# A change to a kernel

A Trainium2 kernel in Tile. Each change is traced through the code before it is run; then its result is given, and at the end why.

## The inputs

From the reference program:

~~~python
D_MODEL = 1024
BATCH = 1
SEQ = 256
DEPTH = 2
HEAD_DIM = 64
A_HEADS = 6
A_KV_HEADS = 2
B_HEADS = 6
C_HEADS = 4
C_KV_HEADS = 2
MIX_WIDTH = HEAD_DIM * (A_HEADS + B_HEADS + C_HEADS)
PROJ_WIDTHS = (A_HEADS * HEAD_DIM, A_KV_HEADS * HEAD_DIM, A_KV_HEADS * HEAD_DIM,
               B_HEADS * HEAD_DIM, B_HEADS * HEAD_DIM, B_HEADS * HEAD_DIM,
               C_HEADS * HEAD_DIM, C_KV_HEADS * HEAD_DIM, C_KV_HEADS * HEAD_DIM)
PROJ_WIDTH = sum(PROJ_WIDTHS)
ROPE_THETA = 10000.0
GRID_W = 64
Q_BLOCK = 128
DILATED_PATTERNS = ((128, 1), (512, 4), (2048, 16))
LOCAL_HALF_WINDOW = 128
LOCAL_BLOCK = 128
PEER_HEADS = 8
N_KEYS = 128
N_EXPERTS = N_KEYS * N_KEYS
PEER_TOPK = 16
PEER_DK = 128
PEER_CHUNK = 128
NORM_EPS = 1e-6
NEG_INF = -1e30
ATTN_SCALE = HEAD_DIM ** -0.5
kernel_name = "hybrid_parallel_heads_peer_encoder"
_drawn_inputs = setup_inputs
def setup_inputs(seed: int = 0) -> dict:
    key = jax.random.key(seed)
    ks = jax.random.split(key, 12)
    f32 = jnp.float32
    nrm = lambda k, shape: jax.random.normal(k, shape, dtype=f32)
    return {
        "x": nrm(ks[0], (BATCH, SEQ, D_MODEL)),
        "attn_norm": 1.0 + 0.02 * nrm(ks[1], (DEPTH, D_MODEL)),
        "w_in": nrm(ks[2], (DEPTH, D_MODEL, PROJ_WIDTH)) * D_MODEL ** -0.5,
        "qk_gain": 1.0 + 0.02 * nrm(ks[3], (DEPTH, 3, 2, HEAD_DIM)),
        "sink_logits": 0.5 * nrm(ks[4], (DEPTH, C_HEADS)),
        "out_norm": 1.0 + 0.02 * nrm(ks[5], (DEPTH, MIX_WIDTH)),
        "w_out": nrm(ks[6], (DEPTH, MIX_WIDTH, D_MODEL)) * MIX_WIDTH ** -0.5,
        "ffn_norm": 1.0 + 0.02 * nrm(ks[7], (DEPTH, D_MODEL)),
        "peer_wq": nrm(ks[8], (DEPTH, D_MODEL, PEER_HEADS * PEER_DK)) * D_MODEL ** -0.5,
        "peer_keys": nrm(ks[9], (DEPTH, PEER_HEADS, 2, N_KEYS, PEER_DK // 2)) * (PEER_DK // 2) ** -0.5,
        "peer_u": nrm(ks[10], (DEPTH, N_EXPERTS, D_MODEL)) * D_MODEL ** -0.5,
        "peer_v": nrm(ks[11], (DEPTH, N_EXPERTS, D_MODEL)) * PEER_HEADS ** -0.5,
    }
def setup_inputs(seed=0):
    import zlib
    import numpy as np
    out = dict(_drawn_inputs(seed))
    spreads = {}
    factors = {'sink_logits': 8.0}
    for name, (base, spread) in spreads.items():
        noise = np.random.default_rng([zlib.crc32(name.encode()), seed]).standard_normal(out[name].shape)
        drawn = base * np.exp(spread * noise) if base else spread * noise
        out[name] = __import__('jax').numpy.asarray(drawn.astype(out[name].dtype))
    for name, factor in factors.items():
        out[name] = (out[name] * factor).astype(out[name].dtype)
    return out
~~~

## The kernel

This version passes the check below. Parts that the changes do not touch are left out, as marked.

~~~python
import math
from contextlib import ExitStack
import concourse.bass as bass
import concourse.tile as tile
from concourse import mybir
from concourse._compat import with_exitstack
F32 = mybir.dt.float32
I32 = mybir.dt.int32
BF = mybir.dt.bfloat16
U32 = mybir.dt.uint32
AF = mybir.ActivationFunctionType
OP = mybir.AluOpType
# ... lines 13 to 22 stand in the diff
C_ID = 0
C_IO = 128
C_BB = 144
C_BC = 656
C_TAB = 1168
C_END = 1680
class Meter:
    def __init__(self, engine, base, column):
        self.engine, self.base, self.column, self.spent = engine, base, column, 0.0
    def __getattr__(self, name):
        f = getattr(self.engine, name)
        def issue(*args, **kw):
            n = 0
            for a in (*args, *kw.values()):
                shape = getattr(a, "shape", None)
                if shape is not None:
                    n = max(n, math.prod(shape[1:]))
            self.spent += self.base + self.column * n
            return f(*args, **kw)
# ... lines 42 to 50 stand in the diff
    cp = ctx.enter_context(tc.tile_pool(name="cp", bufs=1))
# ... lines 52 to 58 stand in the diff
    def slab(name):
        return wp.tile([128, 2048], F32, tag="w8", name=name)
    def bank(tag, name):
        return pa.tile([128, 512], F32, tag=tag, name=name)
# ... lines 63 to 85 stand in the diff
        for i in tiles:
            t = slab(f"{name}{l}_{i}")
            for z in range(parts):
                cs = slice(z * (2048 // parts), (z + 1) * (2048 // parts))
                nc.sync.dma_start(t[:, cs], src[l, i, :, cs])
            dst.setdefault(l, []).append(t)
    def w_kv(l, k, c0, n):
        if n == 256:
            return WKV[l][2].rearrange("p (k c) -> p k c", k=8)[:, k, :]
        i = (0 if c0 == 0 else 3) + k // 4
        return WKV[l][i].rearrange("p (k c) -> p k c", k=4)[:, k % 4, :]
    def w_qi(l, k, c):
        return WQI[l][2 * c + k // 4].rearrange("p (k c) -> p k c", k=4)[:, k % 4, :]
    def w_o(l, m, z):
# ... lines 100 to 126 stand in the diff
        h = sp.tile([128, n], F32, tag="rs_h", name=f"{name}_h")
        r = sp.tile([128, n], F32, tag=tag, name=f"{name}_r")
        dve.tensor_scalar(t, a.bitcast(I32), 1, None, OP.logical_shift_right)
        dve.tensor_scalar(h, a, -0.5, None, OP.mult)
        dve.tensor_scalar(t, t, -1.0, float(0x5F3759DF), OP.mult, OP.add)
        src = t.bitcast(F32)
        for _ in range(3):
            if n == 1:
                dve.scalar_tensor_tensor(out=w, in0=src, scalar=h[:, 0:1], in1=src, op0=OP.mult, op1=OP.mult)
            else:
                dve.tensor_tensor(out=w, in0=src, in1=src, op=OP.mult)
                dve.tensor_tensor(out=w, in0=w, in1=h, op=OP.mult)
            dve.scalar_tensor_tensor(out=r, in0=w, scalar=1.5, in1=src, op0=OP.add, op1=OP.mult)
            src = r
        return r
    def rms_of(src, name, tag="rs_r"):
        sq = big(f"{name}_sq")
        ss = sp.tile([128, 2], F32, tag="ss", name=f"{name}_ss")
# ... lines 145 to 159 stand in the diff
    def norm_h(l, b):
        h = big(f"hT{l}{b}")
        HT[l, b] = h.rearrange("p (k t) -> p k t", k=8)
        def ev(j0, m, p):
# ... lines 164 to 172 stand in the diff
        t2 = big(f"{name}_t2")
        a1 = t1[:, :nh * 64].rearrange("p (h d) -> p h d", d=64)
# ... lines 175 to 192 stand in the diff
                for z in range(2):
# ... lines 194 to 202 stand in the diff
    def proj_kv(l, b, pieces=KCH):
        if (l, b) not in KRAW:
# ... lines 205 to 255 stand in the diff
        if p < 6:
            return 1, [(2 * (p - 3) + s, 2 + 2 * (p - 3) + s) for s in range(2)]
        return 2, [(p - 6 + 2 * s, 8 + s) for s in range(2)]
    KTILE = [0, 0, 0, 1, 2, 3, 4, 4]
    H2, H2T = {}, {}
    GROUPS = ((0, 3), (3, 6), (6, 8))
# ... lines 262 to 272 stand in the diff
                pr = 2 * g + i
                for s in range(2):
                    pe.matmul(SC[g][s][:, i * 256:(i + 1) * 256], QT[s * 64:(s + 1) * 64, pr, :],
                                     KT[s * 64:(s + 1) * 64, KTILE[pr], :], start=True, stop=True)
        def softmax(g):
            P = PR[g] = big(f"P{l}{b}{g}").rearrange("p (j k) -> p j k", j=4)
            m = sp.tile([128, 4], F32, tag="am", name=f"m{l}{b}{g}")
            nm = sp.tile([128, 4], F32, tag="anm", name=f"nm{l}{b}{g}")
            ls = sp.tile([128, 4], F32, tag="als", name=f"l{l}{b}{g}")
            src = {}
            for i in range(2):
                kind, _ = pair_info(2 * g + i)
                for s in range(2):
                    j = 2 * i + s
                    sv = SC[g][s][:, i * 256:(i + 1) * 256]
# ... lines 288 to 298 left out
            dve.tensor_scalar(nm, m, -1.0, None, OP.mult)
            for j in range(4):
                nc.scalar.activation(P[:, j, :], src[j], AF.Exp, bias=nm[:, j:j + 1], scale=1.0,
                                     accum_out=ls[:, j:j + 1])
            es = None
            if g == 3:
                es = sp.tile([128, 4], F32, tag="aes", name=f"es{l}{b}")
                dve.tensor_tensor(out=es, in0=SK, in1=nm, op=OP.add)
                nc.scalar.activation(es, es, AF.Exp)
            SM[g] = ls, es
        def divide(g):
            P = PR[g]
            ls, es = SM[g]
# ... lines 312 to 326 stand in the diff
            hds = []
            for i in range(2):
                kind, hd = pair_info(2 * g + i)
                hds += [(h % 2, 3 * kind + h // 2, vh, 2 * i + s) for s, (h, vh) in enumerate(hd)]
            lo = [a for a in hds if a[0] == 0]
            hi = [a for a in hds if a[0] == 1]
            for pair in zip(lo, hi):
                for t in range(2):
                    for o, mt, vh, j in pair:
# ... lines 336 to 342 stand in the diff
                if a >= e:
                    continue
                src = mix[a // 4][:, a % 4:a % 4 + e - a, :]
                dve.tensor_tensor(out=mT[:, a:e, :], in0=src,
# ... lines 347 to 445 stand in the diff
        EF[l, b] = sp.tile([128, 128], F32, tag="ef", name=f"ef{l}{b}", bufs=1)
        GATE[l, b] = sp.tile([128, 8, 16], F32, tag="gate", name=f"gate{l}{b}")
# ... lines 448 to 487 stand in the diff
        pos = sp.tile([128, 2, 16], U32, tag="rpos", name=f"rpos{nm}")[:, :n]
        FX = {}
        for hh in range(n):
            yield from top16(*[(val[:, p, hh, :], idx[:, p, hh, :], sS[:, p, hh * 128:(hh + 1) * 128], scr[:, p, :])
                               for p in range(2)])
            FX[hh] = sp.tile([128, 2, 16, 16], BF, tag="fx", name=f"fx{nm}{hh}")
            for p in range(2):
                nc.scalar.activation(FX[hh][:, p], idx[:, p, hh, :].unsqueeze(2).to_broadcast([128, 16, 16]),
                                     AF.Copy, scale=128.0 if p == 0 else 1.0)
            c = sp.tile([128, 112], F32, tag="rc", name=f"rc{nm}{hh}")
            dve.tensor_tensor(out=c[:, :64].rearrange("p (a b) -> p a b", a=4),
                                    in0=val[:, 0, hh, 0:4].unsqueeze(2).to_broadcast([128, 4, 16]),
                                    in1=val[:, 1, hh, :].unsqueeze(1).to_broadcast([128, 4, 16]), op=OP.add)
# ... lines 501 to 507 stand in the diff
        aw = sp.tile([128, 2, 16], F32, tag="aw", name=f"aw{nm}")[:, :n]
        ab = sp.tile([128, 2, 2, 16], BF, tag="ab", name=f"ab{nm}")[:, :, :n]
# ... lines 510 to 551 stand in the diff
        t = ROW[l, b, s] = slab(f"uv{l}{b}{s}")
        nc.gpsimd.indirect_dma_start(out=t, out_offset=None, in_=uv_rows[l],
                                     in_offset=bass.IndirectOffsetOnAxis(ap=EI[l, b, s // 16][:, s % 16:s % 16 + 1], axis=0))
    def dots(l, b, s):
        t = ROW[l, b, s]
        nc.vector.scalar_tensor_tensor(out=t[:, :1024], in0=t[:, :1024], scalar=1.0, in1=H2[l, b], op0=OP.mult,
# ... lines 558 to 576 stand in the diff
            dve.tensor_tensor(out=xs, in0=xs, in1=ACC[l, b][z], op=OP.add)
            if l == L - 1:
                nc.sync.dma_start(out[b * 128:(b + 1) * 128, z * 512:(z + 1) * 512], xs)
# ... lines 580 to 607 stand in the diff
    nc.sync.dma_start(GA, gains[0])
# ... lines 609 to 697 stand in the diff
    p = np.arange(128)
    con = np.zeros((128, C_END), np.float32)
# ... lines 700 to 704 left out
    tab = np.zeros((128, 2, 4, 64), np.float32)
# ... lines 706 to 731 left out
def kernel(x, attn_norm, w_in, qk_gain, sink_logits, out_norm, w_out, ffn_norm, peer_wq, peer_keys,
# ... lines 733 to 736 left out
    A = [np.asarray(t) for t in (x, attn_norm, w_in, qk_gain, sink_logits, out_norm, w_out, ffn_norm,
                                 peer_wq, peer_keys, peer_u, peer_v)]
    x, attn_norm, w_in, qk_gain, sink_logits, out_norm, w_out, ffn_norm, peer_wq, peer_keys, peer_u, peer_v = A
    L = w_in.shape[0]
# ... lines 741 to 748 left out
    wkv = np.concatenate([ka, kb, kc, va, vb, vc], axis=2)
    wkv = np.concatenate([slabs(wkv[:, :, :512], 512, 4), slabs(wkv[:, :, 512:768], 256, 8),
                          slabs(wkv[:, :, 768:], 512, 4)], axis=1)
    wqi = slabs(np.concatenate([heads(qa, [0, 3, 1, 4, 2, 5]), qb, heads(qc, [0, 2, 1, 3])], axis=2), 512, 4)
    uv = [np.concatenate([peer_u[l], peer_v[l]], axis=1) for l in range(2)]
    keys = peer_keys.transpose(0, 2, 4, 1, 3).reshape(L, 128, 8, 128)
    gains = np.concatenate([attn_norm.reshape(L, 8, 128).transpose(0, 2, 1),
                            out_norm.reshape(L, 8, 128).transpose(0, 2, 1),
                            ffn_norm.reshape(L, 8, 128).transpose(0, 2, 1)], axis=2)
    e = np.arange(64)
    swA, sw1 = e ^ 16, e ^ 32
    g = qk_gain.reshape(L, 6, 64)
    gs = np.concatenate([g[:, 0:2][:, :, swA], g[:, 2:][:, :, sw1]], axis=1)
    qkg = np.concatenate([g, gs], axis=1).reshape(L, 768)
# ... lines 763 to 769 stand in the diff
    for name, a in arrays.items():
        a = np.ascontiguousarray(a)
        feeds[f"in_{name}_dram"] = a
        args.append(nc.dram_tensor(f"in_{name}_dram", a.shape, mybir.dt.from_np(a.dtype), kind="ExternalInput").ap())
    args.append(nc.dram_tensor("out_0_dram", (256, 1024), F32, kind="ExternalOutput").ap())
# ... lines 775 to 778 left out
~~~

## The check

Each version is built for the chip and then run in the instruction-level simulator with its race detector on. The run must end, and the outputs must be finite and agree with the reference within bounds. A version can fail by a data race, a semaphore race, a deadlock, NaN or inf, wrong values, a read of memory that it has not written, or a refusal by the build. The simulator fills memory that was never written with NaN and refuses most reads of bytes that still belong to an earlier tile. Tile gives a tile its slot at its first write; tiles of one tag take their slots in the order in which the code first writes them, while other ready work may be reordered; a deadlock over slots is found when the kernel is built. The race detector takes semaphore waits and drains, with what follows from them, as order. Queue order serves between TensorE's matmuls and transposes, except in the row-tile case below; on another engine it does not order a compute instruction's write after an earlier compute instruction's read, whatever the distance. It also counts as data races, when nothing orders them, two engines on one PSUM bank and 32-partition quadrant, reads included; two matmuls from different row tiles of one tiling mode into one bank and quadrant; and two Pool instructions in which different Q7 cores both read or both write the same 16 partitions, the cores being counted from each operand's start partition. A wait on an engine's compute instruction covers its earlier compute instructions. Most reads of SBUF or PSUM bytes last written under another tensor's name are refused, padding included.

## Change 1, to the kernel above

~~~diff
--- before.py
+++ after.py
@@ -13,10 +13,12 @@
 AX = mybir.AxisListType
 PSUM = bass.MemoryType.PSUM
 NEG = -3.0e38
-N8 = 15
-DVE_SHARE = 1.15
-PE_SHARE = 0.72
-N4 = 9
+N8 = 16
+N4 = 10
+NPS = 6
+DVE_SHARE = 1.0
+PE_SHARE = 0.75
+AHEAD = 11
 EPS = 1e-6
 NKV = 1280
 NK = 640
@@ -42,9 +44,9 @@
         return issue
 @with_exitstack
 def tile_trunk(ctx: ExitStack, tc: tile.TileContext, x, wkv, wq_in, w_out, wq, keys, uv0, uv1,
-               cons, qkg, sinks, gains, ffn_gain, out):
+               cons, qkg, sinks, gains, out):
     nc = tc.nc
-    dve = Meter(nc.vector, 0.09, 1 / 960)
+    dve = Meter(nc.vector, 0.15, 1 / 960)
     pe = Meter(nc.tensor, 0.0, 4 / 2400)
     L = wkv.shape[0]
     ctx.enter_context(tc.manual_schedule())
@@ -52,7 +54,7 @@
     wp = ctx.enter_context(tc.tile_pool(name="wp", bufs=N8))
     t4 = ctx.enter_context(tc.tile_pool(name="t4", bufs=N4))
     sp = ctx.enter_context(tc.tile_pool(name="sp", bufs=2))
-    pp = ctx.enter_context(tc.tile_pool(name="pp", bufs=4, space=PSUM))
+    pp = ctx.enter_context(tc.tile_pool(name="pp", bufs=NPS, space=PSUM))
     pa = ctx.enter_context(tc.tile_pool(name="pa", bufs=1, space=PSUM))
     def big(name):
         return t4.tile([128, 1024], F32, tag="t4", name=name)
@@ -63,23 +65,20 @@
     def ps(name):
         return pp.tile([128, 512], F32, tag="ps", name=name)
     X = cp.tile([128, 2, 1024], F32, name="X")
-    CON = cp.tile([128, C_END - C_BB], F32, name="CON")
+    CON = cp.tile([128, C_TAB - C_BB], F32, name="CON")
     CI = cp.tile([128, C_BB], F32, name="CI")
     ident = CI[:, C_ID:C_ID + 128]
     iota = CI[:, C_IO:C_IO + 16]
     biasB = CON[:, 0:512].rearrange("p (b k) -> p b k", b=2)
     biasC = CON[:, 512:1024].rearrange("p (b k) -> p b k", b=2)
-    tab = CON[:, 1024:1536].rearrange("p (b t d) -> p b t d", b=2, t=4)
     iox = cp.tile([128, 16, 16], BF, name="iox")
     ones = cp.tile([128, 1], F32, name="ones")
     dve.memset(ones, 1.0)
     KT = cp.tile([128, 5, 256], F32, name="KT")
     V = cp.tile([128, 2, NK], F32, name="V")
     KEYS = cp.tile([128, 8, 128], F32, name="KEYS")
-    FG = cp.tile([128, 1024], F32, name="FG")
     GA = cp.tile([128, 24], F32, name="GA")
     SK = cp.tile([128, 4], F32, name="SK")
-    RT = cp.tile([128, 2, 2, 6, 64], F32, name="RT")
     QT = cp.tile([128, 8, 128], F32, name="QT")
     WKV, WQI, WO, WQ = {}, {}, {}, {}
     def load(src, dst, l, name, tiles, parts=1):
@@ -100,27 +99,37 @@
         return WO[l][m // 2].rearrange("p (m c) -> p m c", m=2)[:, m % 2, z * 512:(z + 1) * 512]
     def w_q(l, k, h):
         return WQ[l][h // 2].rearrange("p (k c) -> p k c", k=8)[:, k, (h % 2) * 128:(h % 2) * 128 + 128]
-    QG = {}
+    QG, TAB, RT = {}, {}, {}
     def load_small(l):
         if l:
             nc.sync.dma_start(GA, gains[l])
         g = QG[l] = big(f"qkg{l}")
         nc.sync.dma_start(g[:, :768], qkg[l].partition_broadcast(128))
+        t = big(f"tab{l}")
+        nc.sync.dma_start(t[:, :512], cons[:, C_TAB:])
+        TAB[l] = t[:, :512].rearrange("p (b t d) -> p b t d", b=2, t=4)
     def load_late(l):
         nc.sync.dma_start(KEYS, keys[l])
         nc.sync.dma_start(SK, sinks[l].partition_broadcast(128))
-        nc.sync.dma_start(FG, ffn_gain[l].partition_broadcast(128))
     def rope_tables(l):
         gv = QG[l][:, :768].rearrange("p (w s d) -> p w s d", w=2, s=6)
         for b in range(2):
+            t = big(f"rt{l}{b}")
+            r = RT[l, b] = t[:, :768].rearrange("p (w s d) -> p w s d", w=2, s=6)
             for m in range(3):
                 for w in range(2):
                     t = 2 * (m > 0) + w
                     dve.tensor_tensor(
-                        out=RT[:, b, w, 2 * m:2 * m + 2, :], in0=gv[:, w, 2 * m:2 * m + 2, :],
-                        in1=tab[:, b, t:t + 1, :].to_broadcast([128, 2, 64]), op=OP.mult)
-                    dve.tensor_scalar(RT[:, b, w, 2 * m, :], RT[:, b, w, 2 * m, :],
-                                            0.125, None, OP.mult)
+                        out=r[:, w, 2 * m:2 * m + 2, :], in0=gv[:, w, 2 * m:2 * m + 2, :],
+                        in1=TAB[l][:, b, t:t + 1, :].to_broadcast([128, 2, 64]), op=OP.mult)
+                    dve.tensor_scalar(r[:, w, 2 * m, :], r[:, w, 2 * m, :], 0.125, None, OP.mult)
+    room = [NPS]
+    def take(n):
+        while room[0] < n:
+            yield 1
+        room[0] -= n
+    def give(n):
+        room[0] += n
     def rsqrt(a, n, name, tag="rs_r"):
         t = sp.tile([128, n], I32, tag="rs_i", name=f"{name}_i")
         w = sp.tile([128, n], F32, tag="rs_w", name=f"{name}_w")
@@ -145,15 +154,19 @@
         for z in range(2):
             nc.scalar.activation(sq[:, z * 512:(z + 1) * 512], src[:, z * 512:(z + 1) * 512], AF.Square,
                                  scale=1.0 / 32, accum_out=ss[:, z:z + 1])
+        yield 1
         dve.tensor_scalar(ss[:, 0:1], ss[:, 0:1], ss[:, 1:2], EPS, OP.add, OP.add)
         return rsqrt(ss[:, 0:1], 1, name, tag)
     def transposes(src, n, dst_evac, name):
         for j0 in range(0, n, 4):
             m = min(4, n - j0)
+            yield from take(1)
             p = ps(f"{name}_{j0}")
             for j in range(m):
                 pe.transpose(p[:, j * 128:(j + 1) * 128],
                                     src[:, (j0 + j) * 128:(j0 + j + 1) * 128], ident)
+            yield 2
+            give(1)
             dst_evac(j0, m, p[:, :m * 128].rearrange("p (j t) -> p j t", t=128))
     HT = {}
     RH = {}
@@ -164,9 +177,10 @@
             dve.tensor_tensor(out=HT[l, b][:, j0:j0 + m, :], in0=p,
                                     in1=GA[:, j0:j0 + m].unsqueeze(2).to_broadcast([128, m, 128]),
                                     op=OP.mult)
-        transposes(X[:, b, :], 8, ev, f"hTp{l}{b}")
-        RH[l, b] = rms_of(X[:, b, :], f"h{l}{b}", f"rh{b}")
-    def qk_rope(raw, h0, nh, groups, b, name):
+        yield from transposes(X[:, b, :], 8, ev, f"hTp{l}{b}")
+        RH[l, b] = yield from rms_of(X[:, b, :], f"h{l}{b}", f"rh{b}")
+        yield 0
+    def qk_rope(raw, h0, nh, groups, rt, name):
         cs = slice(h0 * 64, (h0 + nh) * 64)
         rawv = raw[:, cs].rearrange("p (h d) -> p h d", d=64)
         t1 = big(f"{name}_t1")
@@ -175,18 +189,18 @@
         a2 = t2[:, :nh * 64].rearrange("p (h d) -> p h d", d=64)
         nc.scalar.activation(t1[:, :nh * 64], raw[:, cs], AF.Square, scale=0.125)
         ss = sp.tile([128, nh], F32, tag="qss", name=f"{name}_ss")
-        yield
+        yield 1
         dve.tensor_reduce(out=ss, in_=a1, axis=AX.X, op=OP.add)
         dve.tensor_scalar(ss, ss, EPS, None, OP.add)
-        yield
+        yield 0
         r = rsqrt(ss, nh, f"{name}_r")
-        yield
+        yield 0
         dve.tensor_tensor(out=rawv, in0=rawv, in1=r.unsqueeze(2).to_broadcast([128, nh, 64]),
                                 op=OP.mult)
-        yield
+        yield 0
         for f, n, s in groups:
             dve.tensor_tensor(out=a1[:, f:f + n, :], in0=rawv[:, f:f + n, :],
-                                    in1=RT[:, b, 0, s:s + 1, :].to_broadcast([128, n, 64]), op=OP.mult)
+                                    in1=rt[:, 0, s:s + 1, :].to_broadcast([128, n, 64]), op=OP.mult)
             q = 2 if s < 2 else 1
             e = 32 // q
             for c in range(q):
@@ -194,9 +208,9 @@
                     o = c * 32 + z * e
                     i = c * 32 + (1 - z) * e
                     dve.tensor_tensor(out=a2[:, f:f + n, o:o + e], in0=rawv[:, f:f + n, i:i + e],
-                                            in1=RT[:, b, 1, s:s + 1, o:o + e].to_broadcast([128, n, e]),
+                                            in1=rt[:, 1, s:s + 1, o:o + e].to_broadcast([128, n, e]),
                                             op=OP.mult)
-            yield
+            yield 0
         dve.tensor_tensor(out=rawv, in0=a1, in1=a2, op=OP.add)
     KRAW = {}
     KCH = ((0, 512), (512, 256), (768, 512))
@@ -205,51 +219,59 @@
             KRAW[l, b] = big(f"kraw{l}{b}")
         raw = KRAW[l, b]
         for c0, n in pieces:
+            yield from take(1)
             p = ps(f"pkv{l}{b}{c0}")
             for k in range(8):
                 pe.matmul(p[:, :n], HT[l, b][:, k, :], w_kv(l, k, c0, n), start=(k == 0), stop=(k == 7))
                 if k % 2 == 1:
-                    yield
+                    yield int(k == 7)
             r = RH[l, b][:, 0:1]
+            give(1)
             if c0 == 0:
                 nc.scalar.activation(raw[:, :512], p, AF.Copy, scale=r)
-                yield
-                yield from qk_rope(raw, 0, 8, ((0, 2, 1), (2, 6, 3)), b, f"kr{l}{b}")
+                yield from qk_rope(raw, 0, 8, ((0, 2, 1), (2, 6, 3)), RT[l, b], f"kr{l}{b}")
             elif c0 == 512:
                 nc.scalar.activation(raw[:, 512:640], p[:, :128], AF.Copy, scale=r)
                 nc.scalar.activation(V[:, b, :128], p[:, 128:256], AF.Copy, scale=r)
-                yield
-                yield from qk_rope(raw, 8, 2, ((0, 2, 5),), b, f"ks{l}{b}")
+                yield from qk_rope(raw, 8, 2, ((0, 2, 5),), RT[l, b], f"ks{l}{b}")
             else:
                 nc.scalar.activation(V[:, b, 128:], p, AF.Copy, scale=r)
-            yield
+            yield 0
     def keys_t(l, b, j0, j1):
+        yield from take(1)
         p = ps(f"kT{l}{b}{j0}")[:, :(j1 - j0) * 128]
         for j in range(j0, j1):
             pe.transpose(p[:, (j - j0) * 128:(j - j0 + 1) * 128],
                                 KRAW[l, b][:, j * 128:(j + 1) * 128], ident)
+        yield 1
+        give(1)
         nc.scalar.activation(KT[:, j0:j1, b * 128:(b + 1) * 128], p.rearrange("p (j t) -> p j t", t=128), AF.Copy)
     QRAW = {}
     def proj_q(l, b):
         raw = QRAW[l, b] = big(f"qraw{l}{b}")
         for c in range(2):
+            yield from take(1)
             p = ps(f"pq{l}{b}{c}")
             for k in range(8):
                 pe.matmul(p, HT[l, b][:, k, :], w_qi(l, k, c),
                                  start=(k == 0), stop=(k == 7))
-                if k == 7:
-                    nc.scalar.activation(raw[:, c * 512:(c + 1) * 512], p, AF.Copy, scale=RH[l, b][:, 0:1])
-                yield
+                yield int(k == 7)
+            give(1)
+            nc.scalar.activation(raw[:, c * 512:(c + 1) * 512], p, AF.Copy, scale=RH[l, b][:, 0:1])
     def rope_q(l, b):
         raw = QRAW[l, b]
-        yield from qk_rope(raw, 0, 16, ((0, 6, 0), (6, 6, 2), (12, 4, 4)), b, f"qr{l}{b}")
-        yield
+        yield from qk_rope(raw, 0, 16, ((0, 6, 0), (6, 6, 2), (12, 4, 4)), RT[l, b], f"qr{l}{b}")
+        yield 0
     def queries_t(l, b):
         raw = QRAW[l, b]
-        def ev(j0, m, p):
-            nc.scalar.activation(QT[:, j0:j0 + m, :], p, AF.Copy)
-        transposes(raw, 8, ev, f"qT{l}{b}")
-        yield
+        for j0 in (0, 4):
+            yield from take(1)
+            p = ps(f"qT{l}{b}{j0}")
+            for j in range(4):
+                pe.transpose(p[:, j * 128:(j + 1) * 128], raw[:, (j0 + j) * 128:(j0 + j + 1) * 128], ident)
+            yield 1
+            give(1)
+            nc.scalar.activation(QT[:, j0:j0 + 4, :], p.rearrange("p (j t) -> p j t", t=128), AF.Copy)
     def pair_info(p):
         if p < 3:
             return 0, [(p + 3 * s, s) for s in range(2)]
@@ -262,11 +284,14 @@
     RF = {}
     def attn(l, b, filler=None):
         idle = filler is not None
+        if not idle:
+            yield from take(2)
         mix = [(bank(f"acc{z}", f"mix{l}{b}{z}") if idle else ps(f"mix{l}{b}{z}")).rearrange("p (m q) -> p m q", m=4)
                for z in range(2)]
         mT = big(f"mT{l}{b}").rearrange("p (m q) -> p m q", m=8)
         sq = big(f"msq{l}{b}").rearrange("p (m q) -> p m q", m=8)
-        SC, PR, PTT, SM = {}, {}, {}, {}
+        SC, PR, PTT, SM, RAW, RM = {}, {}, {}, {}, {}, {}
+        put = set()
         def scores(g):
             SC[g] = [ps(f"sc{l}{b}{g}{s}") for s in range(2)]
             for i in range(2):
@@ -312,15 +337,21 @@
             if es is not None:
                 dve.tensor_tensor(out=ls, in0=ls, in1=es, op=OP.add)
             dve.reciprocal(ls, ls)
-            dve.tensor_tensor(out=P, in0=P, in1=ls.unsqueeze(2).to_broadcast([128, 4, 256]),
-                                    op=OP.mult)
+            if idle:
+                dve.tensor_tensor(out=P, in0=P, in1=ls.unsqueeze(2).to_broadcast([128, 4, 256]), op=OP.mult)
+            else:
+                for j in range(4):
+                    nc.scalar.activation(P[:, j, :], P[:, j, :], AF.Copy, scale=ls[:, j:j + 1])
         def values(g):
             P = PR[g]
             PT = big(f"PT{l}{b}{g}").rearrange("p (t j q) -> p t j q", t=2, j=4)
             for t in range(2):
+                yield from take(1)
                 p = ps(f"pt{l}{b}{g}{t}")
                 for j in range(4):
                     pe.transpose(p[:, j * 128:(j + 1) * 128], P[:, j, t * 128:(t + 1) * 128], ident)
+                yield 1
+                give(1)
                 nc.scalar.activation(PT[:, t, :, :], p.rearrange("p (j q) -> p j q", j=4), AF.Copy)
             PTT[g] = PT
         def pv(g):
@@ -336,7 +367,6 @@
                         pe.matmul(mix[mt // 4][o * 64:o * 64 + 64, mt % 4, :], V[:, t, vh * 64:(vh + 1) * 64],
                                          PTT[g][:, t, j, :], start=(t == 0), stop=(t == 1),
                                          skip_group_check=True)
-        RM = {}
         def leave(g):
             m0, m1 = GROUPS[g]
             for a, e in ((m0, min(m1, 4)), (max(m0, 4), m1)):
@@ -347,99 +377,118 @@
                                         in1=GA[:, 8 + a:8 + e].unsqueeze(2).to_broadcast([128, e - a, 128]),
                                         op=OP.mult)
                 nc.scalar.activation(sq[:, a:e, :], src, AF.Square)
+        def norm_sum(g):
+            m0, m1 = GROUPS[g]
+            yield from take(1)
+            t = ps(f"mss{l}{b}{g}")
+            for m in range(m0, m1):
+                pe.matmul(t[:, 0:1], sq[:, m, :], ones, start=(m == m0), stop=(m == m1 - 1))
+            yield 2
+            give(1)
+            ss = sp.tile([128, 1], F32, tag="mss", name=f"mssb{l}{b}{g}")
+            dve.tensor_scalar(ss, t[:, 0:1], 1.0 / (128 * (m1 - m0)), EPS, OP.mult, OP.add)
+            RM[g] = rsqrt(ss, 1, f"mr{l}{b}{g}")
+            yield 0
+        def add(g, z, p):
+            xs = X[:, b, z * 512:(z + 1) * 512]
+            dve.scalar_tensor_tensor(out=xs, in0=p, scalar=RM[g][:, 0:1], in1=xs, op0=OP.mult, op1=OP.add)
+        def product(g, z):
+            m0, m1 = GROUPS[g]
+            p = ps(f"wo{l}{b}{g}{z}")
+            for m in range(m0, m1):
+                pe.matmul(p, mT[:, m, :], w_o(l, m, z), start=(m == m0), stop=(m == m1 - 1))
+            return p
         def project(g):
-            m0, m1 = GROUPS[g]
-            if idle and g == 0:
-                pw = pa.tile([128, 1024], F32, tag="hm", name=f"wo{l}{b}{g}")
-                pz = [pw[:, 0:512], pw[:, 512:1024]]
-            else:
-                pz = [ps(f"wo{l}{b}{g}{z}") for z in range(2)]
-            def norm():
-                t = ps(f"mss{l}{b}{g}")
-                for m in range(m0, m1):
-                    pe.matmul(t[:, 0:1], sq[:, m, :], ones, start=(m == m0), stop=(m == m1 - 1))
-                ss = sp.tile([128, 1], F32, tag="mss", name=f"mssb{l}{b}{g}")
-                dve.tensor_scalar(ss, t[:, 0:1], 1.0 / (128 * (m1 - m0)), EPS, OP.mult, OP.add)
-                return rsqrt(ss, 1, f"mr{l}{b}{g}")
-            if g == 2:
-                r = norm()
+            yield from norm_sum(g)
             for z in range(2):
-                for m in range(m0, m1):
-                    pe.matmul(pz[z], mT[:, m, :], w_o(l, m, z),
-                                     start=(m == m0), stop=(m == m1 - 1))
-                if g < 2 and z == 0:
-                    r = norm()
-                yield
+                yield from take(1)
+                p = product(g, z)
+                yield 2
+                give(1)
+                add(g, z, p)
+                yield 0
+        def front(g):
+            while g > 1 and g - 2 not in put:
+                yield 1
+            yield from take(2)
+            scores(g)
+            yield 2
+            give(2)
+            softmax(g)
+            yield 2
+            divide(g)
+            yield 1
+            yield from values(g)
+        def back():
+            for g in range(4):
+                while g not in PTT:
+                    yield 1
+                pv(g)
+                put.add(g)
+                yield 2
+                if g:
+                    leave(g - 1)
+                    if g == 3:
+                        give(2)
+                    yield 1
+                    yield from project(g - 1)
+        def chain_idle():
+            scores(0)
+            softmax(0)
+            scores(1)
+            softmax(1)
+            divide(0)
+            steps(filler, 4)
+            rest(keys_t(l, 1, 4, 5))
+            rest(values(0))
+            scores(2)
+            divide(1)
+            softmax(2)
+            pv(0)
+            rest(values(1))
+            scores(3)
+            divide(2)
+            softmax(3)
+            pv(1)
+            rest(values(2))
+            leave(0)
+            divide(3)
+            p0 = [product(0, z) for z in range(2)]
+            rest(norm_sum(0))
             for z in range(2):
-                xs = X[:, b, z * 512:(z + 1) * 512]
-                dve.scalar_tensor_tensor(out=xs, in0=pz[z], scalar=r[:, 0:1], in1=xs,
-                                               op0=OP.mult, op1=OP.add)
-        def wait(n):
-            if idle:
-                steps(filler, n)
-        scores(0)
-        yield
-        softmax(0)
-        yield
-        scores(1)
-        yield
-        softmax(1)
-        yield
-        divide(0)
-        wait(4)
-        yield
+                add(0, z, p0[z])
+            pv(2)
+            rest(values(3))
+            leave(1)
+            p1 = [product(1, 0)]
+            rest(norm_sum(1))
+            pv(3)
+            leave(2)
+            p1.append(product(1, 1))
+            for z in range(2):
+                add(1, z, p1[z])
+            rest(norm_sum(2))
+            for z in range(2):
+                add(2, z, product(2, z))
         if idle:
-            keys_t(l, 1, 4, 5)
-        values(0)
-        scores(2)
-        yield
-        divide(1)
-        softmax(2)
-        yield
-        pv(0)
-        values(1)
-        scores(3)
-        yield
-        divide(2)
-        softmax(3)
-        yield
-        pv(1)
-        values(2)
-        yield
-        leave(0)
-        divide(3)
-        yield
-        yield from project(0)
-        pv(2)
-        values(3)
-        yield
-        leave(1)
-        yield
-        p1 = project(1)
-        next(p1)
-        yield
-        pv(3)
-        yield
-        leave(2)
-        yield
-        yield from p1
-        yield from project(2)
+            chain_idle()
+        else:
+            yield from side_by_side(*[front(g) for g in range(4)], back())
         h2t = big(f"h2T{l}{b}").rearrange("p (k t) -> p k t", k=8)
         H2T[l, b] = h2t
         def ev(j0, m, p):
             dve.tensor_tensor(out=h2t[:, j0:j0 + m, :], in0=p,
                                     in1=GA[:, 16 + j0:16 + j0 + m].unsqueeze(2).to_broadcast([128, m, 128]),
                                     op=OP.mult)
-        transposes(X[:, b, :], 8, ev, f"h2Tp{l}{b}")
-        yield
-        RF[l, b] = rms_of(X[:, b, :], f"f{l}{b}", f"rf{b}")
-        yield
+        yield from transposes(X[:, b, :], 8, ev, f"h2Tp{l}{b}")
+        RF[l, b] = yield from rms_of(X[:, b, :], f"f{l}{b}", f"rf{b}")
+        yield 0
     def mixer_in(l, b):
-        H2[l, b] = pa.tile([128, 1024], F32, tag="hm", name=f"h2p{l}{b}")
-        for z in range(2):
-            hs = slice(z * 512, (z + 1) * 512)
-            dve.scalar_tensor_tensor(out=H2[l, b][:, hs], in0=X[:, b, hs], scalar=RF[l, b][:, 0:1],
-                                           in1=FG[:, hs], op0=OP.mult, op1=OP.mult)
+        h2 = H2[l, b] = big(f"h2{l}{b}")
+        def ev(j0, m, p):
+            nc.scalar.activation(h2[:, j0 * 128:(j0 + m) * 128].rearrange("p (j t) -> p j t", t=128), p, AF.Copy,
+                                 scale=RF[l, b][:, 0:1])
+        yield from transposes(H2T[l, b].rearrange("p k t -> p (k t)"), 8, ev, f"h2p{l}{b}")
     BEST, EF, EI, DOT, DONE, GATE, ACT = {}, {}, {}, {}, {}, {}, {}
     def route_alloc(l, b):
         BEST[l, b] = sp.tile([128, 8, 16], F32, tag="best", name=f"best{l}{b}")
@@ -448,40 +497,44 @@
     def top16(*lists):
         for val, idx, src, scr in lists:
             dve.max(out=val[:, 0:8], in_=src)
-        yield
+        yield 0
         for val, idx, src, scr in lists:
             dve.match_replace(out=scr, in_to_replace=val[:, 0:8], in_values=src, imm_value=NEG)
-        yield
+        yield 0
         for val, idx, src, scr in lists:
             dve.max(out=val[:, 8:16], in_=scr)
-        yield
+        yield 0
         for val, idx, src, scr in lists:
             dve.max_index(out=idx[:, 0:8], in_max=val[:, 0:8], in_values=src)
-        yield
+        yield 0
         for val, idx, src, scr in lists:
             dve.max_index(out=idx[:, 8:16], in_max=val[:, 8:16], in_values=scr)
-        yield
+        yield 0
     def route(l, b, h0, n):
         nm = f"{l}{b}{h0}"
+        yield from take(1)
         pq = ps(f"rq{nm}")
         for hh in range(n):
             h = h0 + hh
             for k in range(8):
                 pe.matmul(pq[:, hh * 128:(hh + 1) * 128], w_q(l, k, h),
                                  H2T[l, b][:, k, :], start=(k == 0), stop=(k == 7))
-            yield
+            yield int(hh == n - 1)
         q2 = sp.tile([128, 256], F32, tag="q2", name=f"q2{nm}", bufs=1)
+        give(1)
         nc.scalar.activation(q2[:, :n * 128], pq[:, :n * 128], AF.Copy)
-        yield
+        yield from take(2)
         sS = sp.tile([128, 2, 256], F32, tag="sS", name=f"sS{nm}", bufs=1)
         pk = [ps(f"rs{nm}{p}") for p in range(2)]
         for hh in range(n):
             for p in range(2):
                 pe.matmul(pk[p][:, hh * 128:(hh + 1) * 128], q2[p * 64:(p + 1) * 64, hh * 128:(hh + 1) * 128],
                                  KEYS[p * 64:(p + 1) * 64, h0 + hh, :], start=True, stop=True)
+        yield 1
+        give(2)
         for p in range(2):
             nc.scalar.activation(sS[:, p, :n * 128], pk[p][:, :n * 128], AF.Copy, scale=RF[l, b][:, 0:1])
-        yield
+        yield 1
         val = sp.tile([128, 2, 2, 16], F32, tag="rval", name=f"rv{nm}")[:, :, :n]
         idx = sp.tile([128, 2, 2, 16], U32, tag="ridx", name=f"ri{nm}")[:, :, :n]
         scr = sp.tile([128, 2, 128], F32, tag="rscr", name=f"rscr{nm}", bufs=1)
@@ -501,7 +554,7 @@
             dve.tensor_tensor(out=c[:, 64:].rearrange("p (a b) -> p a b", a=12),
                                     in0=val[:, 0, hh, 4:16].unsqueeze(2).to_broadcast([128, 12, 4]),
                                     in1=val[:, 1, hh, 0:4].unsqueeze(1).to_broadcast([128, 12, 4]), op=OP.add)
-            yield
+            yield 0
             yield from top16((BEST[l, b][:, h0 + hh, :], pos[:, hh, :], c, scr[:, 0, :112]))
         ia = sp.tile([128, 2, 16], I32, tag="ia", name=f"ia{nm}")[:, :n]
         ib = sp.tile([128, 2, 16], I32, tag="ib", name=f"ib{nm}")[:, :n]
@@ -510,42 +563,42 @@
         dve.tensor_scalar(ia, pos.bitcast(I32), 4, None, OP.logical_shift_right)
         dve.tensor_scalar(ib, pos, 48.0, -48.0, OP.max, OP.add)
         dve.tensor_scalar(ib, ib, 2, None, OP.logical_shift_right)
-        yield
+        yield 0
         dve.tensor_tensor(out=aw, in0=ia, in1=ib, op=OP.max)
         dve.tensor_copy(ab[:, 0], aw)
         t1 = sp.tile([128, 2, 16], F32, tag="rt1", name=f"rt1{nm}")[:, :n]
         dve.tensor_scalar(t1, aw, 4.0, 48.0, OP.mult, OP.add)
         dve.scalar_tensor_tensor(out=t1, in0=aw, scalar=16.0, in1=t1, op0=OP.mult, op1=OP.min)
         dve.tensor_tensor(out=ab[:, 1], in0=pos, in1=t1, op=OP.subtract)
-        yield
+        yield 0
         cs = slice(16 * h0, 16 * (h0 + n))
         for hh in range(n):
             eq = sp.tile([128, 2, 16, 16], BF, tag="eq", name=f"eq{nm}{hh}", bufs=1)
             dve.tensor_tensor(out=eq, in0=ab[:, :, hh, :].unsqueeze(2).to_broadcast([128, 2, 16, 16]),
                                     in1=iox.unsqueeze(1).to_broadcast([128, 2, 16, 16]), op=OP.is_equal)
-            yield
+            yield 0
             dve.tensor_tensor(out=eq, in0=eq, in1=FX[hh], op=OP.mult)
-            yield
+            yield 0
             dve.tensor_reduce(out=EF[l, b][:, 16 * (h0 + hh):16 * (h0 + hh) + 16],
                                     in_=eq.rearrange("p w x k -> p k (w x)"), axis=AX.X, op=OP.add)
-            yield
+            yield 0
         ei = sp.tile([128, 32], I32, tag="ei", name=f"ei{nm}", bufs=6)
         dve.tensor_copy(ei[:, :16 * n], EF[l, b][:, cs])
         for hh in range(n):
             EI[l, b, h0 + hh] = ei[:, 16 * hh:16 * hh + 16]
         DONE.setdefault((l, b), set()).update(range(h0, h0 + n))
-        yield
+        yield 0
         g = GATE[l, b][:, h0:h0 + n, :]
         best = BEST[l, b][:, h0:h0 + n, :]
         s = sp.tile([128, 2], F32, tag="gs", name=f"gs{nm}")[:, :n]
         dve.tensor_tensor(out=g, in0=best, in1=best[:, :, 0:1].to_broadcast([128, n, 16]), op=OP.subtract)
         nc.scalar.activation(g, g, AF.Exp)
-        yield
+        yield 1
         dve.tensor_reduce(out=s, in_=g, axis=AX.X, op=OP.add)
         dve.reciprocal(s, s)
         dve.tensor_tensor(out=g, in0=g, in1=s.unsqueeze(2).to_broadcast([128, n, 16]), op=OP.mult)
         GATED.setdefault((l, b), set()).update(range(h0, h0 + n))
-        yield
+        yield 0
     GATED = {}
     ROW, ACC = {}, {}
     def fetch(l, b, s):
@@ -558,19 +611,15 @@
                                        op1=OP.mult, accum_out=DOT[l, b][:, s:s + 1])
     DG = {}
     def weigh(l, b, s):
-        a = ACT[l, b]
-        nc.scalar.activation(a[:, s:s + 2], DOT[l, b][:, s:s + 2], AF.Gelu)
-        gate = GATE[l, b].rearrange("p h k -> p (h k)")
-        for i in range(s, s + 2):
-            nc.scalar.activation(a[:, i:i + 1], a[:, i:i + 1], AF.Copy, scale=gate[:, i:i + 1])
-        for i in range(s, s + 2):
-            d = DG[l, b, i] = sp.tile([128, 128], F32, tag="dg", name=f"dg{l}{b}{i}", bufs=6)
-            nc.scalar.activation(d, ident, AF.Copy, scale=a[:, i:i + 1])
+        a = ACT[l, b][:, s:s + 1]
+        nc.scalar.activation(a, DOT[l, b][:, s:s + 1], AF.Gelu)
+        nc.scalar.activation(a, a, AF.Copy, scale=GATE[l, b].rearrange("p h k -> p (h k)")[:, s:s + 1])
+        d = DG[l, b, s] = sp.tile([128, 128], F32, tag="dg", name=f"dg{l}{b}{s}", bufs=4)
+        nc.scalar.activation(d, ident, AF.Copy, scale=a)
     def gather_up(l, b, s):
-        for i in range(s, s + 2):
-            for h in range(2):
-                nc.tensor.matmul(ACC[l, b][h], DG[l, b, i], ROW[l, b, i][:, 1024 + h * 512:1536 + h * 512],
-                                 start=(i == 0), stop=(i == 127), skip_group_check=True)
+        for h in range(2):
+            nc.tensor.matmul(ACC[l, b][h], DG[l, b, s], ROW[l, b, s][:, 1024 + h * 512:1536 + h * 512],
+                             start=(s == 0), stop=(s == 127), skip_group_check=True)
     def settle(l, b):
         for z in range(2):
             xs = X[:, b, z * 512:(z + 1) * 512]
@@ -580,28 +629,51 @@
     def open_block(l, b):
         DOT[l, b] = sp.tile([128, 128], F32, tag="dot", name=f"dot{l}{b}")
         ACT[l, b] = sp.tile([128, 128], F32, tag="act", name=f"act{l}{b}")
-        mixer_in(l, b)
     uv_rows = (uv0, uv1)
-    def run(*gens):
-        gens = list(gens)
-        while gens:
-            for g in list(gens):
-                if next(g, 0) == 0:
-                    gens.remove(g)
     def chain(*gens):
         for g in gens:
-            for _ in g:
-                yield 1
+            yield from g
     def once(f, *a):
         f(*a)
-        yield 1
+        yield 0
     def steps(gen, n):
         for _ in range(n):
-            if next(gen, 0) == 0:
+            if next(gen, None) is None:
                 return
     def rest(gen):
         for _ in gen:
             pass
+    def side_by_side(*gens):
+        due = {g: 0 for g in gens}
+        now = 0
+        while due:
+            for g in list(due):
+                while due.get(g, now + 1) <= now:
+                    n = next(g, None)
+                    if n is None:
+                        del due[g]
+                    else:
+                        due[g] = now + n
+                        if n == 0:
+                            yield 0
+            if due and min(due.values()) > now:
+                now += 1
+                yield 1
+    class Lane:
+        def __init__(self, *gens):
+            self.gen, self.due, self.left = chain(*gens), 0, True
+        def step(self, now=None):
+            if not self.left or (now is not None and self.due > now):
+                return False
+            n = next(self.gen, None)
+            self.left = n is not None
+            if now is not None:
+                self.due = now + (n or 0)
+            return True
+    def finish(*lanes, until=None):
+        while any(x.left for x in lanes) and not (until and until()):
+            for x in lanes:
+                x.step()
     HEADS = ((0, 1), (1, 1), (2, 2), (4, 2), (6, 2))
     nc.sync.dma_start(X[:, 0, :], x[0:128, :])
     nc.sync.dma_start(CI, cons[:, :C_BB])
@@ -609,89 +681,86 @@
     load(wkv, WKV, 0, "wkv", (0, 1), 2)
     nc.sync.dma_start(X[:, 1, :], x[128:256, :])
     load(wkv, WKV, 0, "wkv", (2,))
-    nc.sync.dma_start(CON[:, 1024:], cons[:, C_TAB:])
     load_small(0)
     load(wkv, WKV, 0, "wkv", (3, 4))
     load(wq_in, WQI, 0, "wqi", range(4))
-    nc.sync.dma_start(CON[:, :1024], cons[:, C_BB:C_TAB])
+    nc.sync.dma_start(CON, cons[:, C_BB:C_TAB])
     load_late(0)
     dve.tensor_copy(iox, iota.unsqueeze(2).to_broadcast([128, 16, 16]))
-    norm_h(0, 0)
+    rest(norm_h(0, 0))
     kv = proj_kv(0, 0)
     steps(kv, 4)
-    norm_h(0, 1)
+    rest(norm_h(0, 1))
     rope_tables(0)
     rest(kv)
     rest(proj_q(0, 0))
     rest(rope_q(0, 0))
-    keys_t(0, 0, 0, 4)
-    keys_t(0, 0, 4, 5)
+    rest(keys_t(0, 0, 0, 4))
+    rest(keys_t(0, 0, 4, 5))
     for l in range(L):
         if l:
-            norm_h(l, 1)
+            rest(norm_h(l, 1))
         load(w_out, WO, l, "wo", range(4))
         rest(proj_kv(l, 1, KCH[:2]))
         if l == 0:
             rest(queries_t(0, 0))
-        keys_t(l, 1, 0, 4)
+        rest(keys_t(l, 1, 0, 4))
         values1 = proj_kv(l, 1, KCH[2:])
-        at = attn(l, 0, values1)
-        steps(at, 5)
-        rest(values1)
+        rest(attn(l, 0, values1))
         load(wq, WQ, l, "wq", range(4))
-        rest(at)
         open_block(l, 0)
         route_alloc(l, 0)
+        rq = Lane(*[route(l, 0, *h) for h in HEADS])
+        def routed(h, b):
+            return len(GATED.get((l, b), ())) >= min(h + 1, 8)
+        hm = mixer_in(l, 0)
         pq1 = proj_q(l, 1)
-        rq = chain(*[route(l, 0, *h) for h in HEADS])
-        def routed(h, b):
-            while len(GATED.get((l, b), ())) < min(h + 1, 8):
-                steps(rq, 1)
         while 0 not in DONE.get((l, 0), ()):
-            steps(rq, 1)
+            rq.step()
+            steps(hm, 1)
             steps(pq1, 1)
-        bg = chain(pq1, rope_q(l, 1), queries_t(l, 1), attn(l, 1))
+        rest(hm)
         fetch(l, 0, 0)
         rest(pq1)
-        routed(1, 0)
+        finish(rq, until=lambda: routed(1, 0))
+        bg = Lane(rope_q(l, 1), queries_t(l, 1), attn(l, 1), mixer_in(l, 1))
+        now = 0
         for b in range(2):
             ACC[l, b] = [bank(f"acc{z}", f"acc{l}{b}{z}") for z in range(2)]
             d0, p0 = dve.spent, pe.spent
             for s in range(128):
-                routed(min(s // 16 + 1, 7) if s % 16 else s // 16, b)
+                now += 1
+                while dve.spent - d0 < DVE_SHARE * (s + 1) and pe.spent - p0 < PE_SHARE * (s + 1):
+                    first, then = (bg, rq) if routed(min((s + AHEAD) // 16 + 1, 7), b) else (rq, bg)
+                    if not (first.step(now) or then.step(now)):
+                        break
+                while not routed(min(s // 16 + 1, 7) if s % 16 else s // 16, b):
+                    if not rq.step():
+                        bg.step()
+                if b == 0 and s == 100:
+                    finish(bg, rq)
+                    route_alloc(l, 1)
+                    rq = Lane(*[route(l, 1, *h) for h in HEADS])
+                if b == 0 and s == 114:
+                    finish(rq, until=lambda: routed(0, 1))
+                    open_block(l, 1)
+                if b == 1 and s == 16 and l + 1 < L:
+                    load_small(l + 1)
+                    load(wkv, WKV, l + 1, "wkv", range(5))
+                    rope_tables(l + 1)
+                    bg = Lane(norm_h(l + 1, 0), proj_kv(l + 1, 0), keys_t(l + 1, 0, 0, 4), keys_t(l + 1, 0, 4, 5),
+                              once(load, wq_in, WQI, l + 1, "wqi", range(4)), once(load_late, l + 1),
+                              proj_q(l + 1, 0), rope_q(l + 1, 0), queries_t(l + 1, 0))
+                if b == 1 and s == 72:
+                    finish(rq, bg, until=lambda: not rq.left)
                 if b or s:
                     fetch(l, b, s)
                 dots(l, b, s)
                 if b == 1 and s == 1:
                     settle(l, 0)
-                turn = 0
-                while dve.spent - d0 < DVE_SHARE * (s + 1) and pe.spent - p0 < PE_SHARE * (s + 1):
-                    gens = (rq, bg) if turn % 2 == 0 else (bg, rq)
-                    if next(gens[0], 0) == 0 and next(gens[1], 0) == 0:
-                        break
-                    turn += 1
-                if s % 2:
-                    weigh(l, b, s - 1)
-                    if s > 1:
-                        gather_up(l, b, s - 3)
-                if b == 0 and s == 100:
-                    rest(bg)
-                    rest(rq)
-                    route_alloc(l, 1)
-                    rq = chain(*[route(l, 1, *h) for h in HEADS])
-                if b == 1 and s == 16 and l + 1 < L:
-                    load_small(l + 1)
-                    load(wkv, WKV, l + 1, "wkv", range(5))
-                    rope_tables(l + 1)
-                    bg = chain(once(norm_h, l + 1, 0), proj_kv(l + 1, 0), once(keys_t, l + 1, 0, 0, 4),
-                               once(keys_t, l + 1, 0, 4, 5), once(load, wq_in, WQI, l + 1, "wqi", range(4)),
-                               once(load_late, l + 1), proj_q(l + 1, 0), rope_q(l + 1, 0), queries_t(l + 1, 0))
-                if b == 1 and s == 72:
-                    rest(rq)
-            gather_up(l, b, 126)
-            if b == 0:
-                open_block(l, 1)
-        rest(bg)
+                weigh(l, b, s)
+                gather_up(l, b, s)
+        finish(bg)
         settle(l, 1)
 def _constants():
     import numpy as np
@@ -763,7 +832,7 @@
     arrays = {
         "x": x.reshape(256, 1024), "wkv": wkv, "wqi": wqi, "w_out": slabs(w_out, 1024, 2),
         "wq": slabs(peer_wq, 256, 8), "keys": keys, "uv0": uv[0], "uv1": uv[1], "cons": _constants(), "qkg": qkg, "sinks": sink_logits[:, [0, 2, 1, 3]],
-        "gains": gains, "ffn_gain": ffn_norm,
+        "gains": gains,
     }
     nc = _bacc.Bacc("TRN2", target_bir_lowering=False, num_devices=1, dynamic_dma_scratch_size=4096)
     feeds, args = {}, []
~~~

### Trace

1. The diff, hunk by hunk.
- Constants: `N8` 15→16 (`w8`, 8 KiB slots), `N4` 9→10 (`t4`, 4 KiB slots), `NPS = 6`, shares, `AHEAD`.
- Pools: `pp` 4→6 banks; the `hm` tag goes; `CON` shrinks; `FG` and `RT` leave `cp`; `tab` and the rope tables become `t4` tiles.
- `take`/`give` keep a Python count `room` of `ps` banks; generators yield delays 0, 1 or 2.
- `transposes`, `norm_h`, `proj_kv`, `keys_t`, `proj_q`, `queries_t`, `values` and `route` become or stay generators with bank counts.
- `divide`: the non-idle form goes to ScalarE. `attn`: `chain_idle`, or `front`/`back` side by side.
- `mixer_in`: H2 is transposed back from H2T into a `t4` tile.
- `weigh`/`gather_up`: one row at a time, no lag; `dg` 6→4.
- Main loop: `Lane`, `finish`, new order; `steps(at, 5)` and `rest(values1)` are removed.
- Inputs: `ffn_gain` is dropped.

2. PSUM space. `pp` takes 6 banks, `acc0` and `acc1` one each, and `hm` (1024 fp32, 2 banks) is gone. 6 + 1 + 1 = 8, the number of banks the Trainium skill gives per partition. It fits.

3. SBUF space, per partition. Added: one `w8` slot, 8192, and one `t4` slot, 4096, together 12288. Removed: 512 columns of `CON`, 2048; `FG`, 4096; `RT`, 2·2·6·64·4 = 6144; together 12288. `dg` gives back 2·512 = 1024. The total falls by 1 KiB, so it fits.

4. Tables. `TAB[l]` is written by the DMA in `load_small`. `rope_tables(0)` runs after `steps(kv, 4)`. Does `kv` need `RT[0, 0]` earlier? Its four steps end at the yield for k=7, before `qk_rope(..., RT[l, b], ...)` is evaluated. `rest(kv)` comes after `rope_tables(0)`. In `rope_tables`, `t` is rebound to an integer only after `r` has been made. This closes.

5. FFN gain. `mixer_in` scales H2T by `RF`, and H2T already carries `GA[:, 16:24]`, filled from `ffn_norm` in `gains`. The transpose back gives tokens on partitions and columns in k order. The product is the same as with `FG`. This closes on the `ev` multiplication in `attn`.

6. The filler of the idle attention, by hand for l=0. `values1 = proj_kv(l, 1, KCH[2:])` has one piece, c0=768 and n=512. `chain_idle` calls `steps(filler, 4)`. With `room[0]` = 6, `take(1)` does not yield. The matmuls run with `if k % 2 == 1: yield int(k == 7)`, so the yields fall at k=1, 3, 5, 7.
- next 1 stops at k=1, next 2 at k=3, next 3 at k=5, next 4 at k=7.
- `give(1)` and `nc.scalar.activation(V[:, b, 128:], p, AF.Copy, scale=r)` stand after that fourth yield and need a fifth `next`.

7. Who makes the fifth `next`? Before the change, `steps(at, 5)` ran the four steps inside `wait(4)`, and then `rest(values1)` finished the generator. The diff removes both lines and puts `rest(attn(l, 0, values1))`. Inside `attn` the name `filler` is used only at `idle = filler is not None` and `steps(filler, 4)`. `chain_idle` goes on to `rest(keys_t(l, 1, 4, 5))` and never returns to `filler`. The main loop next loads `wq`. So `V[:, 1, 128:640]` is never written in layer 0. The other calls of `proj_kv` with the c0=768 piece in layer 0 are for b=0 only, and write `V[:, 0, 128:]`. In layer 1 the same call is cut at the same place.

8. Who reads those bytes? `pv(g)` reads `V[:, t, vh * 64:(vh + 1) * 64]` for t=0 and 1. For g=0, pairs 0 and 1 have kind 0 and vh 0 or 1, columns 0..127, which the c0=512 piece wrote for b=1 in `rest(proj_kv(l, 1, KCH[:2]))`. For g=1, pair 3 has vh = 2 + 2·0 + s, that is 2 and 3: columns 128..255. At t=1 that is `V[:, 1, 128:256]`, unwritten. `V` is a `cp` tile with its own place, so no earlier data stands there: the simulator's fill is NaN. `pv(1)` is a plain call in `chain_idle`, with no condition before it, and `leave`, `add` and X follow from its result. Nothing masks the operand: a zero probability times NaN is still NaN.

9. Side effect: the skipped `give(1)` leaves `room[0]` at 5 after layer 0's idle attention. Can Python spin? `back`, `front` and `take` in `side_by_side` all get turns; the two mix banks and two scores banks fit in 5. The forced loop `while not routed(...): if not rq.step(): bg.step()` gives `bg` no turn while `rq` waits in `take(2)`, so a spin is conceivable if `bg` holds four banks there. `AHEAD` steps `rq` first well before, so a spin depends on the metered budget and is not shown.

10. Accumulator banks. `ACC[l, 1]` takes the single slots of `acc0` and `acc1` at its first write, now `gather_up(l, 1, 0)` at s=0. `settle(l, 0)`, the last reader of `ACC[l, 0]`, stands at b=1, s=1, later in the code; before, the first gather came at s=3. Is this a cycle? TensorE waits at s=0 for VectorE's `settle`. `dots(l, 1, 1)` before it needs only a gathered row and `H2[l, 1]`. A cycle needs VectorE work between the two that depends on a matmul queued after that gather. Ordinary steps put at least `yield 1` between a matmul and its evacuation, so that falls at s=2. The forced loop for `routed(1, 1)` at s=1 ignores `now`, and would make a cycle if head 1 of b=1 were not routed by then and a matmul of it were queued after that gather. From s=114 to 127 the budget lets `rq` go on. By estimate, about 90 µs of metered VectorE work by s=100 against a budget of 1.0 per row leaves room for head 1. A deadlock is possible here but not certain.

11. `dg` with 4 slots: `weigh` for s then `gather_up` for s, so each slot's reader is already in the code before its reuse four rows later. This closes. The ScalarE `divide` reads `ls[:, j:j + 1]` after `dve.reciprocal`, a legal per-partition scale operand for ACTIVATE by the Trainium skill. This closes too.

12. Weighing. The missing fifth step is certain on every schedule: `V[:, 1, 128:640]` has no writer before `pv(1)` in the first attention. The slot order around `settle` and the bank count are only possible faults, although they would show at the build, before any run. The likeliest first failure is a read of memory never written, met as NaN by TensorE; naming it by the NaN itself is the nearest alternative.

Verdict before the run: it reads memory that it has not written, or goes out of bounds (chance of passing: 4 in 100).

### Result

The version read memory that it had not written, or went out of bounds.

~~~text
RuntimeError: Attempt to read data for sbuf tensor V_82 (id: 12) accessed memory that's uninitialized
~~~

## Trying a fix

Steps 6 to 8 found this fault. The message names V_82, the tile V: values1 stops at its fourth yield, so V[:, 1, 128:640] stays unwritten when pv(1) reads V[:, 1, 128:256]. The repair must finish filler before pv(1); where steps(filler, 4) stands is earliest.

~~~diff
--- before.py
+++ after.py
@@ -439,5 +439,5 @@
             softmax(1)
             divide(0)
-            steps(filler, 4)
+            rest(filler)
             rest(keys_t(l, 1, 4, 5))
             rest(values(0))
~~~

The filler now runs through give(1) and the ScalarE copy before any values are multiplied, in both layers, so V is whole and room[0] returns to 6. Four score banks and one projection bank fit in six. The fuller count can change how the lanes interleave, and the early gather around settle(l, 0), or a value error the first fault hid, could still show. The failing version did build, which favours a pass. Chance of passing: 72 in 100.

The patched version passed the check.

The pass confirms that `V` is whole before it is read and that the outputs stay within bounds; the patched version was not run on a chip. The patch cures the fault: the missing copy is really issued. It gives up no part of the change. "is earliest" is false: `rest(filler)` could also stand before `scores(0)`, as its operands are ready there. After `rest(keys_t(l, 1, 4, 5))` would serve too.

## Why change 1 failed

The check's own text decides the case: a version may not read memory that it has not written. Before the change, `rest(values1)` after `steps(at, 5)` finished the generator and so protected the read.

A chip would be harmed too (not run): by the code, both layers would multiply by whatever that SBUF held, since the same call is cut at the same place in layer 1 and nothing ever writes those columns.

The trace in hindsight. The forecast of the failure was right, and by the real cause. Steps 6 to 8 decided it.

The first result settles step 10 for the failing version: the program was built and reached the simulator, so no slot deadlock stopped it, and the spin of step 9 did not occur while the code was traced. Step 10 rested on an estimate of metered work, and step 9 left its spin unshown. The patched version keeps the `settle` order of step 10 and passes; step 9's lost `give(1)` is restored there.

To carry over. When a generator gets or loses yields, or the call that drains it is removed, count the `next` calls it still receives and check that the statements after the last counted yield are reached in time: here the evacuation copy before the first read of what it writes, and the `give` before a `take` needs its bank.
